# A change to a kernel

A Trainium2 kernel in raw Bass for eight cores. Each change is traced through the code before it is run; then its result is given, and at the end why.

## The inputs

From the reference program:

~~~python
D_MODEL = 1024
BATCH = 8
SEQ = 8192
DEPTH = 1
DEC_BATCH = 16
DEC_SEQ = 32
PAST_LEN = 1024
CHUNK = 64
EPS = 1e-6
D_INNER = 2 * D_MODEL
M_HEAD_DIM = 64
M_HEADS = D_INNER // M_HEAD_DIM
M_GROUPS = 4
M_HPG = M_HEADS // M_GROUPS
D_STATE = 128
CONV_W = 4
CONV_DIM = D_INNER + 2 * M_GROUPS * D_STATE
A_HEADS = 16
A_KV = 4
A_REP = A_HEADS // A_KV
A_HEAD_DIM = 64
A_WIDTH = A_HEADS * A_HEAD_DIM
WINDOW = 128
BAND = WINDOW // CHUNK
ROT_DIM = A_HEAD_DIM // 4
ROPE_THETA = 500000.0
ATTN_ROWS = min(WINDOW, PAST_LEN)
D_FF = 2816
IN_SIZES = (D_INNER, CONV_DIM, M_HEADS, A_WIDTH, A_KV * A_HEAD_DIM, A_KV * A_HEAD_DIM, D_MODEL, D_MODEL)
D_IN_PROJ = sum(IN_SIZES)
IN_SPLITS = tuple(int(s) for s in np.cumsum(IN_SIZES)[:-1])
def setup_inputs(seed: int = 0) -> dict:
    key = jax.random.key(seed)
    ks = iter(jax.random.split(key, 32))
    f32 = jnp.float32
    def nrm(shape, scale):
        return jax.random.normal(next(ks), shape, f32) * scale
    def gain(shape):
        return 1.0 + nrm(shape, 0.02)
    dt_u = jax.random.uniform(next(ks), (DEPTH, M_HEADS), f32)
    dt0 = jnp.exp(dt_u * (math.log(0.1) - math.log(0.001)) + math.log(0.001))
    dt_bias = dt0 + jnp.log(-jnp.expm1(-dt0))
    a_log = jnp.log(jax.random.uniform(next(ks), (DEPTH, M_HEADS), f32, minval=1.0, maxval=16.0))
    return {
        'x_prompt': nrm((BATCH, SEQ, D_MODEL), 1.0),
        'x_sample': nrm((DEC_BATCH, DEC_SEQ, D_MODEL), 1.0),
        'state_conv': nrm((DEPTH, DEC_BATCH, CONV_W - 1, CONV_DIM), 1.0),
        'state_ssm': nrm((DEPTH, DEC_BATCH, M_HEADS, M_HEAD_DIM, D_STATE), 0.1),
        'cache_k': nrm((DEPTH, DEC_BATCH, ATTN_ROWS, A_KV, A_HEAD_DIM), 1.0),
        'cache_v': nrm((DEPTH, DEC_BATCH, ATTN_ROWS, A_KV, A_HEAD_DIM), 1.0),
        'ffn1_pre_g': gain((DEPTH, D_MODEL)),
        'ffn1_w_gu': nrm((DEPTH, D_MODEL, 2 * D_FF), D_MODEL ** -0.5),
        'ffn1_w_down': nrm((DEPTH, D_FF, D_MODEL), D_FF ** -0.5),
        'ffn1_post_g': gain((DEPTH, D_MODEL)),
        'mix_pre_g': gain((DEPTH, D_MODEL)),
        'w_in': nrm((DEPTH, D_MODEL, D_IN_PROJ), D_MODEL ** -0.5),
        'conv_w': nrm((DEPTH, CONV_W, CONV_DIM), CONV_W ** -0.5),
        'conv_b': nrm((DEPTH, CONV_DIM), 0.02),
        'dt_bias': dt_bias,
        'a_log': a_log,
        'd_skip': gain((DEPTH, M_HEADS)),
        'm_norm_g': gain((DEPTH, D_INNER)),
        'attn_sink': nrm((DEPTH, A_HEADS), 1.0),
        'w_br_m': nrm((DEPTH, D_INNER, D_MODEL), D_INNER ** -0.5),
        'w_br_a': nrm((DEPTH, A_WIDTH, D_MODEL), A_WIDTH ** -0.5),
        'w_o': nrm((DEPTH, D_MODEL, D_MODEL), D_MODEL ** -0.5),
        'mix_post_g': gain((DEPTH, D_MODEL)),
        'ffn2_pre_g': gain((DEPTH, D_MODEL)),
        'ffn2_w_gu': nrm((DEPTH, D_MODEL, 2 * D_FF), D_MODEL ** -0.5),
        'ffn2_w_down': nrm((DEPTH, D_FF, D_MODEL), D_FF ** -0.5),
        'ffn2_post_g': gain((DEPTH, D_MODEL)),
    }
~~~

## The kernel

This version passes the check below. Parts that the changes do not touch are left out, as marked.

~~~python
import contextlib
import math
import numpy as np
import ml_dtypes
import concourse.bass as bass
import concourse.mybir as mybir
from concourse.bass_utils import run_bass_kernel_spmd
F32 = mybir.dt.float32
BF16 = mybir.dt.bfloat16
AF = mybir.ActivationFunctionType
ALU = mybir.AluOpType
AX = mybir.AxisListType
P = 128
D = 1024
DFF = 2816
DI = 2048
CONV = 3072
NH = 32
HP = 64
NS = 128
NG = 4
KC = 8
FC = 22
DINP = 8736
EPS = 1e-6
PAST_LEN = 1024
ROT = 16
THETA = 500000.0
OFF_Z, OFF_XBC, OFF_DT, OFF_Q, OFF_K, OFF_V, OFF_GM, OFF_GA = 0, 2048, 5120, 5152, 6176, 6432, 6688, 7712
ENGS = ("pe", "act", "dve", "pool", "sp")
class Buf:
    __slots__ = ("name", "last_w", "readers", "excl")
    def __init__(self, name="", pending=None):
        self.name = name
        self.excl = False
        self.last_w = None
        self.readers = list(pending) if pending else []
# ... lines 38 to 41 left out
class DmaKey:
    def __init__(self, sem, grouped=False):
        self.sem = sem
        self.n = 0
        self.grouped = grouped
PE_GHZ = 2.4
SEM_NS = 70.0
DMA_BPNS = 300.0
CAST_BPNS = 95.0
TABLE_NS = 1400.0
NONPE = {"mix": 0.5}
BOOST = {"ffn": 0.0}
HEAD = {"ringA": 0.3, "ringB": 0.3, "xio": 0.3, "cast": 100.0, "mix": 0.05}
WINDOW = {"cast": 100000, "ringA": 100, "ringB": 100, "xio": 100, "mix": 600, "ffn": 600}
TABS = {
# ... lines 57 to 59 left out
def hpush(h, x):
    h.append(x)
    i = len(h) - 1
    while i > 0:
        p = (i - 1) >> 1
        if h[p] <= x:
            break
        h[i] = h[p]
        i = p
    h[i] = x
# ... lines 70 to 87 left out
def free_elems(ap):
    n = 1
    for d in ap.shape[1:]:
        n *= d
    return n
class Rec:
    def __init__(self, nc):
        self.nc = nc
        self.ops = []
        self.lane = "mix"
        self.cyc = 0
        self.streams = {e: [] for e in ENGS}
        self.sems = {e: nc.alloc_semaphore("sem_" + e) for e in ENGS}
        self.final_keys = []
    def key(self, name, grouped=False):
        self.nk = getattr(self, "nk", 0) + 1
        return DmaKey(self.nc.alloc_semaphore("dk%d_%s" % (self.nk, name)), grouped)
    def op(self, eng, method, reads, writes, *args, key=None, **kwargs):
        o = Op()
        o.eng = eng
        o.fn = (method, args, kwargs)
        o.key = key
        o.is_dma = key is not None
        o.sig = False
        o.count = None
        o.seq = len(self.ops)
        o.lane = self.lane
        o.cyc = self.cyc
        o.users = []
        o.vc = None
        if key is not None:
            key.n += 1
            o.ord = key.n
        deps = {}
        ex = [b for b in reads if b.excl]
        if ex:
            writes = list(writes) + [b for b in ex if b not in writes]
        def add(d, kind):
            if d is o:
                return
            w = d.is_dma or not (d.eng == eng and not o.is_dma and eng == "pe")
            c = deps.get(d.seq)
            if c is None or (w and not c[1]):
                deps[d.seq] = (d, w)
        for b in reads:
            if b.last_w is not None:
                add(b.last_w, "raw")
        for b in writes:
            if b.last_w is not None:
                add(b.last_w, "waw")
            for r in b.readers:
                add(r, "war")
        o.deps = list(deps.values())
        for b in reads:
            b.readers.append(o)
        for b in writes:
            b.last_w = o
            b.readers = []
        self.cost(o)
        self.ops.append(o)
        return o
# ... lines 149 to 167 left out
        src = kw.get("in_", kw.get("in0", out))
# ... lines 169 to 188 left out
    @staticmethod
    def pending(bufs):
        out = {}
        for b in bufs:
            for d in ([b.last_w] if b.last_w is not None else []) + b.readers:
                out[d.seq] = d
        return list(out.values())
# ... lines 196 to 226 left out
        def push(o):
            if pos[o.seq] >= oldest[o.lane] + WINDOW[o.lane]:
                hpush(parked[o.lane], (pos[o.seq], o.seq))
            else:
                hpush(future[o.eng], (o.ready, o.seq))
# ... lines 232 to 326 left out
    def emit(self):
# ... lines 328 to 336 left out
        while left:
            moved = False
            for e in names:
                st = self.streams[e]
                while heads[e] < len(st):
# ... lines 342 to 389 left out
                    moved = True
            assert moved
        for e in ENGS:
            c = 0
            for o in self.streams[e]:
                if o.sig and not o.is_dma:
                    c += 1
                    o.count = c
        sems = self.sems
        def runner(en):
            def f(e):
                for o in self.streams[en]:
# ... lines 402 to 407 left out
                    attach = None
                    if items and not o.is_dma:
                        attach = items.pop(0)
                    for s, v in items:
                        e.wait_ge(s, v)
                    m, a, kw = o.fn
                    ins = getattr(e, m)(*a, **kw)
                    if attach is not None:
                        ins._wait_ge(attach[0], attach[1])
                    if o.is_dma:
                        ins.then_inc(o.key.sem, 16)
                    elif o.sig:
                        ins.then_inc(sems[en], 1)
                if en == "sp":
                    for k in self.final_keys:
                        if k.n > 0:
                            e.wait_ge(k.sem, 16 * k.n)
            return f
        with nc.Block() as blk:
            blk.tensor(runner("pe"))
            blk.scalar(runner("act"))
            blk.vector(runner("dve"))
            blk.gpsimd(runner("pool"))
            blk.sync(runner("sp"))
class TT:
    def __init__(self, ap, nb=1, name=""):
        self.ap = ap
        self.span = None
        self.b = [Buf(name) for _ in range(nb)]
    def renew(self, pending):
        self.b = [Buf("", pending) for _ in self.b]
def prod(xs):
    r = 1
    for x in xs:
        r *= x
    return r
class Blk:
    pass
class Tile:
    pass
class Seq:
    pass
DN_GROUPS = ((0, 8), (8, 8), (16, 6))
NPS_MIX = 4
NXB = 4
VW = 72
def build(n_prompt, NB, n_samp=2, samp_len=32, stages="all"):
    nc = bass.Bass("TRN2", target_bir_lowering=False)
    R = Rec(nc)
    TMAX = 128 * NB
    nt = n_prompt // TMAX
    assert nt * TMAX == n_prompt
    NPOSX = n_prompt + n_samp * samp_len
    def din(name, shape, dt=F32):
        return nc.dram_tensor(name, list(shape), dt, kind="ExternalInput").ap()
    def dout(name, shape, dt=F32):
        return nc.dram_tensor(name, list(shape), dt, kind="ExternalOutput").ap()
    xp = din("xp", [n_prompt, D])
    xs = din("xs", [n_samp * samp_len, D])
    st_conv = din("st_conv", [n_samp, 3, CONV])
    st_ssm = din("st_ssm", [n_samp, DI, NS])
    ck = din("ck", [n_samp, 128, 256])
    cv = din("cv", [n_samp, 128, 256])
    w_gu = [din("w_gu1", [D, 2 * DFF]), din("w_gu2", [D, 2 * DFF])]
    w_dn = [din("w_dn1", [DFF, D]), din("w_dn2", [DFF, D])]
    w_in = din("w_in", [D, DINP])
    w_brm = din("w_brm", [DI, D])
    w_bra = din("w_bra", [D, D])
    w_o = din("w_o", [D, D])
    NPAR = PAR["_n"]
    params_d = din("params", [P, NPAR])
    NCB = CB["_n"]
# ... lines 480 to 483 left out
    conv_p = dout("conv_p", [3, CONV])
    ssm_p = dout("ssm_p", [DI, NS])
    rows_p = min(128, n_prompt)
    k_p = dout("k_p", [rows_p, 256])
    v_p = dout("v_p", [rows_p, 256])
    conv_s = dout("conv_s", [n_samp, 3, CONV])
    ssm_s = dout("ssm_s", [n_samp, DI, NS])
    k_s = dout("k_s", [n_samp * samp_len, 256])
    v_s = dout("v_s", [n_samp * samp_len, 256])
    def out_key(name):
        k = R.key(name)
        R.final_keys.append(k)
        return k
    def sb(name, shape, dt=F32):
        return nc.alloc_sbuf_tensor(name, list(shape), dt)
    def tt(name, shape, dt=F32, nb=1):
        t = sb(name, shape, dt)
        return TT(t[:], nb, name)
    class Arena:
        def __init__(self, name, nbytes):
            self.t = sb(name, [P, nbytes // 2], BF16)
            self.nbytes = nbytes
            self.off = 0
            self.hi = 0
        def carve(self, shape, dt, nb=1, name=""):
            nel = prod(shape[1:])
            esz = 2 if dt == BF16 else 4
            nbytes = (nel * esz + 31) // 32 * 32
            assert self.off + nbytes <= self.nbytes, (name, self.off, nbytes, self.nbytes)
            a = self.t[:, self.off // 2:(self.off + nel * esz) // 2]
            self.off += nbytes
            self.hi = max(self.hi, self.off)
            if dt == F32:
                a = a.bitcast(F32)
            if len(shape) == 3:
                a = a.rearrange("p (a b) -> p a b", b=shape[2])
            elif len(shape) == 4:
                a = a.rearrange("p (a b c) -> p a b c", b=shape[2], c=shape[3])
            t_ = TT(a, nb, name)
            t_.span = (self.off - nbytes, self.off)
            return t_
# ... lines 525 to 529 left out
    def pv(name):
        o, n = PAR[name]
        return par.ap[:, o:o + n]
    def cv_(name):
        o, n = CB[name]
        return cbf.ap[:, o:o + n]
# ... lines 536 to 556 left out
    class PsPool:
        def __init__(self):
            self.banks = []
            for i in range(8):
                t = nc.alloc_psum_tensor("ps%d" % i, [P, 512], F32)
                tb = TT(t[:], 1, "ps%d" % i)
                tb.bf = t[:].bitcast(BF16)
                tb.b[0].excl = True
                tb.home = "mix" if i < NPS_MIX else "ffn"
                self.banks.append(tb)
            self.free = {h: [x for x in self.banks if x.home == h] for h in ("mix", "ffn")}
        def next(self):
            return self.free[R.lane].pop(0)
        def rel(self, *bs):
            for b in bs:
                self.free[b.home].append(b)
    psum = PsPool()
    @contextlib.contextmanager
    def lane(name):
        was = R.lane
        R.lane = name
        yield
        R.lane = was
    SLOT = 4096
    units = {}
    unit_defs = {}
    NCK = 12
    cast_keys = [R.key("cast%d" % i) for i in range(NCK)]
    cast_dummy = [Buf("castd%d" % i) for i in range(NCK)]
    cast_i = [0]
    unit_order = []
    def def_unit(name, n, srcs, grp):
        unit_defs[name] = (n, srcs, grp)
        unit_order.append(name)
    def make_unit(name):
        n, srcs, grp = unit_defs[name]
        d = nc.dram_tensor("wb_" + name, [P, n], BF16, kind="Internal").ap()
        bs = []
        for dv, src in srcs:
            b = Buf(name)
            ci = cast_i[0] % NCK
            cast_i[0] += 1
            with lane("cast"):
                R.op("pool", "dma_start", [], [b, cast_dummy[ci]], out=dv(d), in_=src, key=cast_keys[ci])
            bs.append(b)
        units[name] = (d, bs, n)
    def get_unit(name):
        return units[name]
    def kcview(w, c0, ncols):
        return w.rearrange("(kc p) n -> p kc n", p=P)[:, :, c0:c0 + ncols]
    def v3(k):
        return lambda d: d.rearrange("p (k n) -> p k n", k=k)
    for f in range(2):
        wg = w_gu[f].rearrange("(kc p) (gu x) -> p kc gu x", p=P, gu=2)
        for u in range(11):
            srcs = []
            for gu in range(2):
                srcs.append(((lambda gu: lambda d: d.rearrange("p (kc gu x) -> p kc gu x", kc=KC, gu=2)[:, :, gu, :])(gu),
                             wg[:, :, gu, 2 * u * 128:2 * u * 128 + 256]))
            def_unit("gu%d_%d" % (f, u), KC * 512, srcs, "gu%d" % f)
        wd = w_dn[f].rearrange("(kc p) n -> p kc n", p=P)
        for half in range(2):
            for gi, (k0, nk) in enumerate(DN_GROUPS):
                def_unit("dn%d_%d_%d" % (f, half, gi), nk * 512, [(v3(nk), wd[:, k0:k0 + nk, half * 512:(half + 1) * 512])], "dn%d" % f)
    for u in range(6):
        def_unit("xbc%d" % u, KC * 512, [(v3(KC), kcview(w_in, OFF_XBC + u * 512, 512))], "win_a")
# ... lines 623 to 640 left out
    for u in range(2):
        def_unit("wo%d" % u, KC * 512, [(v3(KC), kcview(w_o, u * 512, 512))], "wo")
    def prepass(seq):
        for name in seq:
            if name not in units:
                make_unit(name)
    def ffn_unit_seq(f):
        s_ = []
        for u in range(11):
            s_.append("gu%d_%d" % (f, u))
        for half in range(2):
            for gi in range(3):
                s_.append("dn%d_%d_%d" % (f, half, gi))
        return s_
    def mix_unit_seq():
        s_ = []
        for u in range(6):
            s_.append("xbc%d" % u)
        s_.append("dtv")
        for u in range(4):
            s_.append("z%d" % u)
        for u in range(2):
            s_.append("q%d" % u)
        s_.append("kdup")
        for u in range(4):
            s_.append(("gm%d" if u % 2 == 0 else "ga%d") % (u // 2))
        for u in range(4):
            s_.append("brm%d" % u)
        for u in range(2):
            s_.append("bra%d" % u)
        for u in range(2):
            s_.append("wo%d" % u)
        return s_
    class WStream:
        def __init__(self, name, nslot):
            self.seq = []
            self.lane = "ring" + name
            self.issued = 0
            self.cons = 0
            self.nslot = nslot
            self.look = nslot - 1
            self.ring = [tt("wslot%s%d" % (name, i), [P, SLOT], BF16) for i in range(nslot)]
            self.keys = [R.key("ring%s%d" % (name, i)) for i in range(nslot)]
        def _issue(self):
            i = self.issued
            d, bs, n = get_unit(self.seq[i])
            slot = self.ring[i % self.nslot]
            with lane(self.lane):
                R.op("sp", "dma_start", bs, slot.b, out=slot.ap[:, 0:n], in_=d, key=self.keys[i % self.nslot])
            self.issued += 1
        def acquire(self, name, hold=0):
            i = self.cons
            assert self.seq[i] == name, (self.seq[i], name)
            while self.issued < min(len(self.seq), i + 1 + self.look - hold):
                self._issue()
            self.cons += 1
            return self.ring[i % self.nslot]
    tiles = []
    prompt = Seq()
    samp = [Seq() for _ in range(n_samp)]
    for t in range(nt):
        tl = Tile()
        tl.blocks = []
        for b in range(NB):
            k = Blk()
            k.n = 128
            k.seq = prompt
            k.pos0 = (t * NB + b) * 128
            k.first = (k.pos0 == 0)
            k.last = (k.pos0 + 128 == n_prompt)
            k.is_samp = False
            tl.blocks.append(k)
        r0 = t * TMAX
        tl.src = xp[r0:r0 + TMAX, :].rearrange("(b p) d -> p b d", p=128)
        tl.dst = yp[r0:r0 + TMAX, :].rearrange("(b p) d -> p b d", p=128)
        tl.runs = [(prompt, 0, TMAX)]
        tl.cscol = r0
        tl.is_samp = False
        tiles.append(tl)
    tl = Tile()
    tl.blocks = []
    for b in range(n_samp):
# ... lines 723 to 725 left out
        k.pos0 = PAST_LEN
        k.first = True
        k.last = True
        k.is_samp = True
        k.sidx = b
        tl.blocks.append(k)
    tl.src = xs.rearrange("(b p) d -> p b d", p=samp_len)
    tl.dst = ys.rearrange("(b p) d -> p b d", p=samp_len)
    tl.runs = [(samp[b], b * samp_len, samp_len) for b in range(n_samp)]
    tl.cscol = n_prompt
    tl.is_samp = True
    tiles.append(tl)
    for tl in tiles:
        c = 0
        for bi, k in enumerate(tl.blocks):
            k.col0 = c
            k.bi = bi
            c += k.n
        tl.T = c
        tl.n = tl.blocks[0].n
        tl.nb = len(tl.blocks)
    prepass(ffn_unit_seq(0) + mix_unit_seq() + ffn_unit_seq(1))
    wsA = WStream("A", 3)
    wsB = WStream("B", 2)
    NBX = max(NB, n_samp)
    x_bufs = [tt("x%d" % i, [P, NBX, D], F32, nb=NBX) for i in range(NXB)]
    x_keys = [R.key("x%d" % i) for i in range(NXB)]
    xst_keys = [out_key("xst%d" % i) for i in range(NXB)]
    xnT = tt("xnT", [P, KC, TMAX], BF16, nb=NBX)
    uT = tt("uT", [P, KC, TMAX], BF16, nb=NBX)
    hT = tt("hT", [P, FC, TMAX], BF16, nb=FC)
    sg = [tt("sg%d" % i, [P, TMAX], F32) for i in range(2)]
    class Scr:
        def __init__(self, nm, width):
            self.junk = tt("junk" + nm, [P, width], BF16)
            self.etmp = tt("etmp" + nm, [P, 512], F32)
            self.stat = [tt("stat%s%d" % (nm, i), [P, 8], F32) for i in range(4)]
            self.i = 0
        def new_stat(self):
            s_ = self.stat[self.i % 4]
            self.i += 1
            return s_
    scrA = Scr("A", 2048)
    scrB = Scr("B", 1024)
    def load_x(ti):
        tl = tiles[ti]
        xb = x_bufs[ti % NXB]
        with lane("xio"):
            R.op("sp", "dma_start", [], xb.b, out=xb.ap[0:tl.n, 0:tl.nb, :], in_=tl.src, key=x_keys[ti % NXB])
    def store_x(ti):
        tl = tiles[ti]
        xb = x_bufs[ti % NXB]
        with lane("xio"):
            R.op("sp", "dma_start", xb.b, [], out=tl.dst, in_=xb.ap[0:tl.n, 0:tl.nb, :], key=xst_keys[ti % NXB])
    def rstd_from(ssq_ap, n, st, col, dim, extra, eps=EPS):
        e2 = float(extra) ** 2
        c = st.ap[0:n, col:col + 1]
        R.op("pool", "tensor_scalar", st.b, st.b, out=c, in0=ssq_ap, scalar1=1.0 / (dim * e2), scalar2=eps / e2, op0=ALU.mult, op1=ALU.add)
        R.op("pool", "tensor_tensor", st.b + dconst.b, st.b, out=c, in0=c, in1=dconst.ap[0:n, 48:49], op=ALU.pow)
    def norm_T(tl, xb, g_ap, dst, scr):
        for k in tl.blocks:
            n = k.n
            st = scr.new_stat()
            junk = scr.junk
            xin = xb.ap[0:n, k.bi, :]
            xbb = [xb.b[k.bi]]
            R.op("act", "activation", xbb, junk.b + st.b, out=junk.ap[0:n, 0:D], in_=xin, func=AF.Square, accum_out=st.ap[0:n, 0:1])
            rstd_from(st.ap[0:n, 0:1], n, st, 1, D, 1.0)
            xn = junk.ap[0:n, 0:1024]
            R.op("act", "activation", xbb + st.b, junk.b, out=xn, in_=xin, func=AF.Copy, scale=st.ap[0:n, 1:2])
            ps = psum.next()
            ptv = ps.bf.rearrange("p (a b) -> p a b", b=128)
            for kc in range(KC):
                R.op("pe", "transpose", junk.b + cbf.b, ps.b, ptv[:, kc, 0:n], junk.ap[0:n, kc * 128:(kc + 1) * 128], ident[0:n, 0:n])
            R.op("dve", "tensor_tensor", ps.b + par.b, [dst.b[k.bi]], out=dst.ap[:, :, k.col0:k.col0 + n], in0=ptv[:, :, 0:n],
                 in1=g_ap.unsqueeze(2).to_broadcast([P, KC, n]), op=ALU.mult)
            psum.rel(ps)
    def post_norm_add(xb, k, accs, g_ap, scale, scr, eps=EPS):
        n = k.n
        st = scr.new_stat()
        junk = scr.junk
        for h in range(2):
            R.op("act", "activation", accs[h].b, junk.b + st.b, out=junk.ap[0:n, h * 512:(h + 1) * 512], in_=accs[h].ap[0:n, :], func=AF.Square,
                 accum_out=st.ap[0:n, h:h + 1])
        R.op("dve", "tensor_tensor", st.b, st.b, out=st.ap[0:n, 2:3], in0=st.ap[0:n, 0:1], in1=st.ap[0:n, 1:2], op=ALU.add)
        rstd_from(st.ap[0:n, 2:3], n, st, 3, D, scale, eps)
        for h in range(2):
            et = scr.etmp
            R.op("dve", "scalar_tensor_tensor", accs[h].b + st.b + par.b, et.b, out=et.ap[0:n, :], in0=accs[h].ap[0:n, :], scalar=st.ap[0:n, 3:4],
                 in1=g_ap[0:n, h * 512:(h + 1) * 512], op0=ALU.mult, op1=ALU.mult)
            xsl = xb.ap[0:n, k.bi, h * 512:(h + 1) * 512]
            R.op("pool", "tensor_tensor", et.b + [xb.b[k.bi]], [xb.b[k.bi]], out=xsl, in0=et.ap[0:n, :], in1=xsl, op=ALU.add)
    def ffn_norm(tl, xb, f):
        norm_T(tl, xb, gpre[f], xnT, scrB)
    def ffn_up(tl, xb, f):
        T = tl.T
        for u in range(11):
            slot = wsB.acquire("gu%d_%d" % (f, u))
            wv = slot.ap.rearrange("p (kc gu jj c) -> p kc gu jj c", kc=KC, gu=2, jj=2)
            for jj in range(2):
                j = 2 * u + jj
                gps = psum.next()
                ups = psum.next()
                for gu, ps in ((0, gps), (1, ups)):
                    for kc in range(KC):
                        R.op("pe", "matmul", slot.b + xnT.b[0:tl.nb], ps.b, ps.ap[:, 0:T], lhsT=wv[:, kc, gu, jj, :], rhs=xnT.ap[:, kc, 0:T],
                             start=(kc == 0), stop=(kc == KC - 1))
                s = sg[j % 2]
                R.op("act", "activation", gps.b, s.b, out=s.ap[:, 0:T], in_=gps.ap[:, 0:T], func=AF.Tanh, scale=0.5)
                R.op("dve", "scalar_tensor_tensor", gps.b + s.b, s.b, out=s.ap[:, 0:T], in0=s.ap[:, 0:T], scalar=1.0, in1=gps.ap[:, 0:T],
                     op0=ALU.add, op1=ALU.mult)
                R.op("dve", "scalar_tensor_tensor", ups.b + s.b, [hT.b[j]], out=hT.ap[:, j, 0:T], in0=s.ap[:, 0:T], scalar=0.5, in1=ups.ap[:, 0:T],
                     op0=ALU.mult, op1=ALU.mult)
                psum.rel(gps, ups)
    def ffn_down(tl, xb, f):
        accs = [[psum.next() for _ in tl.blocks] for _ in range(2)]
        for half in range(2):
            for gi, (k0, nk) in enumerate(DN_GROUPS):
                slot = wsB.acquire("dn%d_%d_%d" % (f, half, gi))
                wv = slot.ap[:, 0:nk * 512].rearrange("p (k n) -> p k n", k=nk)
                for kk in range(nk):
                    kc = k0 + kk
                    for k in tl.blocks:
                        R.op("pe", "matmul", slot.b + [hT.b[kc]], accs[half][k.bi].b, accs[half][k.bi].ap[0:k.n, :],
                             lhsT=hT.ap[:, kc, k.col0:k.col0 + k.n], rhs=wv[:, kk, :], start=(kc == 0), stop=(kc == FC - 1))
        for k in tl.blocks:
            a2 = [accs[0][k.bi], accs[1][k.bi]]
            post_norm_add(xb, k, a2, gpost[f], 0.5, scrB)
            psum.rel(*a2)
    do_mix = stages in ("all", "mix")
    if do_mix:
        for si, s in enumerate([prompt] + samp):
            s.halo = tt("halo%d" % si, [P, 24, 3], F32)
        hbufs = [(tt("hTa", [P, DI], F32, nb=4), tt("hTa_bf", [P, DI], BF16, nb=4))]
        prompt.h, prompt.hbf = hbufs[0]
        for i, s in enumerate(samp):
            s.h, s.hbf = hbufs[0]
        kT_all = tt("kT_all", [P, 4, (NB + 1) * 128], BF16, nb=NB + 1)
        v_all = tt("v_all", [P, NB + 1, 4, VW], BF16, nb=NB + 1)
        R.op("pool", "memset", [], prompt.halo.b, prompt.halo.ap, 0.0)
        R.op("pool", "memset", [], prompt.h.b, prompt.h.ap, 0.0)
        R.op("pool", "memset", [], prompt.hbf.b, prompt.hbf.ap, 0.0)
        R.op("pool", "memset", [], v_all.b, v_all.ap, 1.0)
        mx = Arena("mx", MX_BYTES[NB])
        ymT = mx.carve([P, 16, TMAX], BF16, nb=NBX, name="ymT")
        PREW = max(3 + TMAX, n_samp * (3 + samp_len))
        pre = [mx.carve([P, PREW], F32, name="pre") for _ in range(2)]
        acc = [mx.carve([P, TMAX], F32, name="acc") for _ in range(2)]
        xc = [mx.carve([P, TMAX], BF16, name="xc") for _ in range(2)]
        xh_tok = mx.carve([P, NBX, DI], BF16, nb=NBX, name="xh_tok")
        B_tok = mx.carve([P, NBX, 512], BF16, nb=NBX, name="B_tok")
        BT = mx.carve([P, 4, TMAX], BF16, name="BT")
        CT = mx.carve([P, 4, TMAX], BF16, name="CT")
        dtw = mx.carve([P, NBX, 32], F32, nb=NBX, name="dtw")
        dtA = mx.carve([P, NBX, 32], BF16, nb=NBX, name="dtA")
        base = mx.off
        zs = mx.carve([P, NBX, DI], BF16, nb=NBX, name="zs")
        xdt = mx.carve([P, 1024], BF16, nb=2, name="xdt")
        xdtw = mx.carve([P, 1024], BF16, nb=2, name="xdtw")
        rhs1 = [mx.carve([P, 8, 128], BF16, name="rhs1") for _ in range(2)]
        xd = mx.carve([P, 1024], BF16, nb=2, name="xd")
        Eb = [mx.carve([P, 8, 128], BF16, name="E") for _ in range(2)]
        Gm = [mx.carve([P, 8, 128], BF16, name="G") for _ in range(2)]
        cbm = mx.carve([P, 4, 128], BF16, name="cbm")
        t1 = [mx.carve([P, 512], F32, name="t1") for _ in range(1)] * 2
        t2 = [mx.carve([P, 512], F32, name="t2") for _ in range(2)]
        eacs = mx.carve([P, 64], F32, name="eacs")
        SSDB = [zs, xdt, xdtw] + rhs1 + [xd] + Eb + Gm + [cbm, t1[0]] + t2 + [eacs]
        yg = tt("yg", [P, DI], F32, nb=4)
        yn = scrA.junk
        hstage_ap = yg.ap.rearrange("p (c n) -> p c n", n=128)
        kvout0 = scrA.etmp.ap[:, 0:256], scrA.etmp.b
        kvout1 = scrA.etmp.ap[:, 256:512], scrA.etmp.b
        cs = tt("cs_sb", [P, 2, TMAX], F32)
        mx.off = base
        gates = [mx.carve([P, 8, TMAX], BF16, nb=8, name="gate%d" % i) for i in range(2)]
        qT = mx.carve([P, 8, TMAX], BF16, nb=8, name="qT")
        attnT = mx.carve([P, 8, TMAX], BF16, nb=NBX, name="attnT")
        rt1 = [mx.carve([P, TMAX], F32, name="rt1") for _ in range(2)]
        rt2 = [mx.carve([P, TMAX], F32, name="rt2") for _ in range(2)]
        qb = [mx.carve([P, TMAX], BF16, name="qb") for _ in range(2)]
        den = [mx.carve([P, 8], F32, name="den") for _ in range(2)]
        mid_ = mx.off
        mixf = mx.carve([P, 8, TMAX], F32, nb=8, name="mixf")
        mx.off = mid_
        PT = [mx.carve([P, 4, 128], BF16, name="PT") for _ in range(4)]
        attn_tok = [mx.carve([P, 1024], BF16, name="attn_tok") for _ in range(2)]
        mx.off = base
        krot_f = mx.carve([P, 4, 128], F32, name="krot_f")
        bt = rt1
        mixedT = qT
        ATTB = [krot_f, qT, attnT] + rt1 + rt2 + qb + den + PT + attn_tok
        arena_all = SSDB + ATTB + gates + [mixf]
        cs_key = R.key("cs")
        misc_keys = {}
        def misc_out(name, reads, **kw):
            k = out_key("o_" + name)
            R.op("sp", "dma_start", reads, [], key=k, **kw)
        def enter(to):
            was = [(t_.span, t_.b) for t_ in arena_all]
            for t_ in to:
                lo, hi = t_.span
                t_.renew(Rec.pending([b for (l, h), bs in was if l < hi and lo < h for b in bs]))
        def bc3(ap2, a, b_):
            return ap2.unsqueeze(2).to_broadcast([ap2.shape[0], a, b_])
        def bcm(ap2, a, b_):
            return ap2.unsqueeze(1).to_broadcast([ap2.shape[0], a, b_])
        def lkey(nm):
            return R.key(nm)
        def load_halo(k):
            s = k.seq
            for r in range(3):
                R.op("sp", "dma_start", [], s.halo.b, out=s.halo.ap[:, :, r], in_=st_conv[k.sidx, r].rearrange("(c p) -> p c", p=P),
                     key=lkey("lh%d_%d" % (k.sidx, r)), allow_slow_non_contiguous=True)
        def load_seq_state_ssm(k):
            s = k.seq
            b = k.sidx
            R.op("sp", "dma_start", [], yg.b, out=hstage_ap, in_=st_ssm[b].rearrange("(c p) n -> p c n", p=P), key=lkey("ls%d" % b))
            for c4 in range(4):
                ps = psum.next()
                pv4 = ps.ap.rearrange("p (a b) -> p a b", b=128)
                for cc in range(4):
                    c = c4 * 4 + cc
                    R.op("pe", "transpose", [yg.b[c4]] + par.b, ps.b, pv4[:, cc, :], hstage_ap[:, c, :], identf)
                R.op("act", "activation", ps.b, [s.h.b[c4]], out=s.h.ap[:, c4 * 512:(c4 + 1) * 512], in_=ps.ap, func=AF.Copy)
                R.op("dve", "tensor_scalar", ps.b, [s.hbf.b[c4]], out=s.hbf.ap[:, c4 * 512:(c4 + 1) * 512], in0=ps.ap, scalar1=1.0, scalar2=None, op0=ALU.mult)
                psum.rel(ps)
        def load_seq_state_kv(k):
            b = k.sidx
            ckf = rt1[b % 2]
            cvf = rt2[b % 2]
            assert TMAX >= 256
            R.op("sp", "dma_start", [], ckf.b, out=ckf.ap[:, 0:256], in_=ck[b], key=lkey("lk%d" % b))
            R.op("sp", "dma_start", [], cvf.b, out=cvf.ap[:, 0:256], in_=cv[b], key=lkey("lv%d" % b))
            kd = attn_tok[b % 2]
            kdv = kd.ap[:, 0:512].rearrange("p (j t c) -> p j t c", j=4, t=2)
            for dd in range(2):
                R.op("dve", "tensor_copy", ckf.b, kd.b, out=kdv[:, :, dd, :], in_=ckf.ap[:, 0:256].rearrange("p (j c) -> p j c", c=64))
            ps = psum.next()
            ptv = ps.bf.rearrange("p (a b) -> p a b", b=128)
            for j in range(4):
                R.op("pe", "transpose", kd.b + cbf.b, ps.b, ptv[:, j, :], kd.ap[:, j * 128:(j + 1) * 128], ident)
            R.op("act", "activation", ps.b, [kT_all.b[0]], out=kT_all.ap[:, :, 0:128], in_=ptv[:, 0:4, :], func=AF.Copy)
            psum.rel(ps)
            R.op("act", "activation", cvf.b, [v_all.b[0]], out=v_all.ap[:, 0, :, 0:64], in_=cvf.ap[:, 0:256].rearrange("p (j c) -> p j c", c=64),
                 func=AF.Copy)
        def store_seq_state(k):
# ... lines 973 to 990 left out
        def m1_xbc(tl):
            T = tl.T
# ... lines 993 to 997 left out
            def views(c):
                pr = pre[c % 2]
                prv = pr.ap[:, 0:nruns * W3].rearrange("p (r w) -> p r w", w=W3)
                ac = acc[c % 2]
                acv = ac.ap[:, 0:T].rearrange("p (r w) -> p r w", w=ln)
                if c < 16:
                    dap, dbufs = xc[c % 2].ap[:, 0:T], xc[c % 2].b
                elif c < 20:
                    dap, dbufs = BT.ap[:, c - 16, 0:T], BT.b
                else:
                    dap, dbufs = CT.ap[:, c - 20, 0:T], CT.b
                return pr, prv, ac, acv, dap, dbufs
# ... lines 1010 to 1028 left out
            def s2(c):
                pr, prv, ac, acv, dap, dbufs = views(c)
                for j in range(3):
                    R.op("dve", "scalar_tensor_tensor", pr.b + par.b + ac.b, ac.b, out=acv, in0=prv[:, :, j:j + ln],
                         scalar=convw[:, c * 4 + j:c * 4 + j + 1], in1=acv, op0=ALU.mult, op1=ALU.add)
                R.op("act", "activation", ac.b + par.b, dbufs, out=dap, in_=ac.ap[:, 0:T], func=AF.Silu)
# ... lines 1035 to 1092 left out
        def m3_ssd(tl, k, mid=None):
            L = k.n
# ... lines 1095 to 1112 left out
            def stA(g):
                r1 = rhs1[g % 2]
                E = Eb[g % 2]
# ... lines 1116 to 1136 left out
            def stB(g):
                E = Eb[g % 2]
                G_ = Gm[g % 2]
# ... lines 1140 to 1157 left out
            def stC(g):
                S_ps = psum.next()
                R.op("pe", "matmul", [B_tok.b[bi], xdtw.b[g % 2]], S_ps.b, S_ps.ap[:, :], lhsT=B_tok.ap[0:L, bi, g * 128:(g + 1) * 128],
                     rhs=xdtw.ap[0:L, (g % 2) * 512:(g % 2 + 1) * 512], start=True, stop=True)
                hsl = s.h.ap[:, g * 512:(g + 1) * 512]
                R.op("pool", "tensor_tensor", [s.h.b[g]] + eacs.b, [s.h.b[g]], out=v3_(hsl), in0=v3_(hsl), in1=bc3(decay[:, 8 * g:8 * g + 8], 8, 64), op=ALU.mult)
                R.op("dve", "tensor_tensor", [s.h.b[g]] + S_ps.b, [s.h.b[g]], out=hsl, in0=S_ps.ap[:, :], in1=hsl, op=ALU.add)
                psum.rel(S_ps)
                R.op("act", "activation", [s.h.b[g]], [s.hbf.b[g]], out=s.hbf.ap[:, g * 512:(g + 1) * 512], in_=hsl, func=AF.Copy)
# ... lines 1167 to 1174 left out
        def m3_norm(tl, k):
            L = k.n
# ... lines 1177 to 1191 left out
        def rope(ps, T, i, dst_ap, dst_bufs, kout_j=None):
            q_b = qb[i % 2]
            a1 = rt1[i % 2]
            a2 = rt2[i % 2]
            R.op("act", "activation", ps.b, q_b.b, out=q_b.ap[:, 0:T], in_=ps.ap[:, 0:T], func=AF.Copy)
            sw = psum.next()
            R.op("pe", "matmul", q_b.b + cbf.b, sw.b, sw.ap[:, 0:T], lhsT=rm, rhs=q_b.ap[:, 0:T], start=True, stop=True)
            R.op("dve", "tensor_tensor", ps.b + cs.b, a1.b, out=a1.ap[:, 0:T], in0=ps.ap[:, 0:T], in1=cs.ap[:, 0, 0:T], op=ALU.mult)
            R.op("dve", "tensor_tensor", sw.b + cs.b, a2.b, out=a2.ap[:, 0:T], in0=sw.ap[:, 0:T], in1=cs.ap[:, 1, 0:T], op=ALU.mult)
            psum.rel(sw)
            return a1, a2
        def m4_qkv(tl):
            T = tl.T
# ... lines 1205 to 1317 left out
        def m4_save_prev(tl):
            if tl.is_samp:
                return
            R.op("act", "activation", [kT_all.b[NB]], [kT_all.b[0]], out=kT_all.ap[:, :, 0:128], in_=kT_all.ap[:, :, NB * 128:(NB + 1) * 128], func=AF.Copy)
            R.op("pool", "tensor_copy", [v_all.b[NB]], [v_all.b[0]], out=v_all.ap[:, 0, :, :], in_=v_all.ap[:, NB, :, :])
        def m5_gates(tl):
            T = tl.T
# ... lines 1325 to 1337 left out
        def m5_merge(tl, xb):
            T = tl.T
# ... lines 1340 to 1352 left out
            for u in range(2):
# ... lines 1354 to 1367 left out
                yield
            slots = [wsA.acquire("wo%d" % half, half) for half in range(2)]
            for k in tl.blocks:
                a2 = [psum.next(), psum.next()]
                for half in range(2):
                    wv = slots[half].ap.rearrange("p (k n) -> p k n", k=KC)
                    for kc in range(KC):
                        R.op("pe", "matmul", slots[half].b + [mixedT.b[kc]], a2[half].b, a2[half].ap[0:k.n, :],
                             lhsT=mixedT.ap[:, kc, k.col0:k.col0 + k.n], rhs=wv[:, kc, :], start=(kc == 0), stop=(kc == KC - 1))
                post_norm_add(xb, k, a2, gpost["m"], 1.0, scrA, 4.0 * EPS)
                psum.rel(*a2)
        def front(tl, xb):
            norm_T(tl, xb, gpre["m"], uT, scrA)
            for k in tl.blocks:
                if k.is_samp:
                    load_halo(k)
            yield
            for _ in m1_xbc(tl):
                yield
        def middle(tl):
# ... lines 1388 to 1390 left out
            for k in tl.blocks:
                if k.is_samp:
                    load_seq_state_ssm(k)
                if k.is_samp or k.last:
                    if pk is not None:
                        m3_norm(tl, pk)
                    m3_ssd(tl, k)
                    m3_norm(tl, k)
                    pk = None
                else:
                    m3_ssd(tl, k, (lambda q: lambda: m3_norm(tl, q))(pk) if pk is not None else None)
                    pk = k
                if k.last:
                    store_seq_state(k)
            if pk is not None:
                m3_norm(tl, pk)
        def back(tl):
            enter(ATTB)
            m4_qkv(tl)
            for k in tl.blocks:
                if k.is_samp:
                    load_seq_state_kv(k)
                m4_attn(tl, k)
            m4_save_prev(tl)
            enter(gates + [mixf])
            m5_gates(tl)
    NT = len(tiles)
    FRONT = ["xbc%d" % u for u in range(6)]
    MERGE = ["brm0", "brm1", "brm2", "brm3", "bra0", "bra1", "wo0", "wo1"]
    MIDDLE = ["dtv", "z0", "z1", "z2", "z3", "q0", "q1", "kdup", "gm0", "ga0", "gm1", "ga1"]
    wsA.seq += FRONT
    for t in range(NT):
        wsA.seq += MIDDLE
        for i in range(6):
            if t + 1 < NT:
                wsA.seq.append(FRONT[i])
            wsA.seq.append(MERGE[i])
        wsA.seq += MERGE[6:]
    ffns = [(0, 0)]
    for t in range(NT):
        if t + 1 < NT:
            ffns.append((t + 1, 0))
        if t > 0:
            ffns.append((t - 1, 1))
    ffns.append((NT - 1, 1))
    for t, f in ffns:
        wsB.seq += ffn_unit_seq(f)
    fi = [0]
    normed = set()
    def run_norm(i):
        if i < len(ffns) and i not in normed:
            normed.add(i)
            t, f = ffns[i]
            ffn_norm(tiles[t], x_bufs[t % NXB], f)
    mixed = [-1]
    def run_ffn(t, f):
        i = fi[0]
        assert ffns[i] == (t, f)
        with lane("ffn"):
            run_norm(i)
            xb = x_bufs[t % NXB]
            ffn_up(tiles[t], xb, f)
            if i + 1 < len(ffns) and (ffns[i + 1][1] == 0 or mixed[0] >= ffns[i + 1][0]):
                run_norm(i + 1)
            ffn_down(tiles[t], xb, f)
        fi[0] += 1
    def run(*gens):
        live = list(gens)
        while live:
            for g in list(live):
                if next(g, True):
                    live.remove(g)
    R.cyc = -1
    load_x(0)
    load_x(1)
    run_ffn(0, 0)
    run(front(tiles[0], x_bufs[0]))
    for t in range(NT):
        R.cyc = t
        if t + 2 < NT:
            load_x(t + 2)
        if t + 1 < NT:
            run_ffn(t + 1, 0)
        if t > 0:
            run_ffn(t - 1, 1)
            store_x(t - 1)
        middle(tiles[t])
        back(tiles[t])
        mg = m5_merge(tiles[t], x_bufs[t % NXB])
        if t + 1 < NT:
            fr = front(tiles[t + 1], x_bufs[(t + 1) % NXB])
            next(fr)
            run(fr, mg)
        else:
            run(mg)
        mixed[0] = t
    R.cyc = NT
    run_ffn(NT - 1, 1)
    store_x(NT - 1)
    R.emit()
    return nc
MX_BYTES = {2: 62208, 4: 150 * 1024}
def _layout(entries):
    d = {}
    o = 0
    for name, n in entries:
        d[name] = (o, n)
        o += n
    d["_n"] = o
    return d
PAR = _layout([("gpre1", 8), ("gpre2", 8), ("gmix", 8), ("gmn", 16), ("convw", 96), ("convb", 24),
               ("gpost1", 1024), ("gpost2", 1024), ("gpostm", 1024), ("dtb", 32), ("alog", 32), ("dskip", 32),
               ("sink", 16), ("identf", 128), ("negcol", 2)])
CB = _layout([("ident", 128), ("tri", 128), ("trs", 128), ("ones", 128), ("rm", 128)])
def pack_params(inp):
    a = np.zeros((P, PAR["_n"]), np.float32)
    def put(name, v):
        o, n = PAR[name]
        a[:, o:o + n] = v
    def chunked(v):
        return np.asarray(v, np.float32).reshape(-1, P).T
    def bc(v):
        return np.broadcast_to(np.asarray(v, np.float32).reshape(1, -1), (P, np.asarray(v).size))
# ... lines 1514 to 1535 left out
    def put(name, v):
        o, n = CB[name]
        a[:, o:o + n] = v.reshape(P, n)
# ... lines 1539 to 1565 left out
N_CORES = 8
NB_DEFAULT = 2
# ... lines 1568 to 1573 left out
    cs = np.stack([np.concatenate([cos_t, cos_t[:, n_prompt:]], axis=1), np.concatenate([sin_t, sin_t[:, n_prompt:]], axis=1)], axis=1)
    cs = np.ascontiguousarray(cs, dtype=np.float32)
# ... lines 1576 to 1607 left out
def kernel(**inputs):
    n_prompt = int(np.asarray(inputs["x_prompt"]).shape[1])
    n_cores = int(np.asarray(inputs["x_prompt"]).shape[0])
    nc = build(n_prompt, NB_DEFAULT)
    maps = make_in_maps(inputs, n_prompt, n_cores)
    res = run_bass_kernel_spmd(nc, maps, core_ids=list(range(n_cores)))
    return gather(res.results, n_prompt, n_cores)
~~~

## The check

Each version is built for the chip and then run in the instruction-level simulator with its race detector on. The run must end, and the outputs must be finite and agree with the reference within bounds. A version can fail by a data race, a semaphore race, a deadlock, NaN or inf, wrong values, a read of memory that it has not written, or a refusal by the build. The simulator fills memory that was never written with NaN and refuses most reads of bytes that still belong to an earlier tile.

## Change 1, to the kernel above

~~~diff
--- before.py
+++ after.py
@@ -450,6 +450,7 @@
 DN_GROUPS = ((0, 8), (8, 8), (16, 6))
 NPS_MIX = 4
 NXB = 4
+PRO = 9
 VW = 72
 def build(n_prompt, NB, n_samp=2, samp_len=32, stages="all"):
     nc = bass.Bass("TRN2", target_bir_lowering=False)
@@ -671,6 +672,24 @@
         for u in range(2):
             s_.append("wo%d" % u)
         return s_
+    res = {}
+    def make_resident(name, slot):
+        n, srcs, grp = unit_defs[name]
+        d = nc.dram_tensor("wb_" + name, [P, n], BF16, kind="Internal").ap()
+        for dv, src in srcs:
+            ci = cast_i[0] % NCK
+            cast_i[0] += 1
+            with lane("cast"):
+                R.op("pool", "dma_start", [], slot.b + [cast_dummy[ci]], out=dv(slot.ap[:, 0:n]), in_=src, key=cast_keys[ci])
+        res[name] = slot
+        units[name] = (d, [Buf(name)], n)
+    def keep_resident(name):
+        d, bs, n = units[name]
+        with lane("xio"):
+            R.op("sp", "dma_start", res[name].b, bs, out=d, in_=res[name].ap[:, 0:n], key=keep_keys[len(kept) % 4])
+        kept.append(name)
+    keep_keys = [R.key("keep%d" % i) for i in range(4)]
+    kept = []
     class WStream:
         def __init__(self, name, nslot):
             self.seq = []
@@ -744,20 +763,26 @@
         tl.T = c
         tl.n = tl.blocks[0].n
         tl.nb = len(tl.blocks)
-    prepass(ffn_unit_seq(0) + mix_unit_seq() + ffn_unit_seq(1))
     wsA = WStream("A", 3)
     wsB = WStream("B", 2)
     NBX = max(NB, n_samp)
+    NPRO = min(PRO, nt)
+    mx = Arena("mx", MX_BYTES[NB])
+    static = []
+    def cv_tt(name, shape, dt=F32, nb=1):
+        t = mx.carve(shape, dt, nb, name)
+        static.append(t)
+        return t
     x_bufs = [tt("x%d" % i, [P, NBX, D], F32, nb=NBX) for i in range(NXB)]
     x_keys = [R.key("x%d" % i) for i in range(NXB)]
     xst_keys = [out_key("xst%d" % i) for i in range(NXB)]
     xnT = tt("xnT", [P, KC, TMAX], BF16, nb=NBX)
-    uT = tt("uT", [P, KC, TMAX], BF16, nb=NBX)
+    uT = cv_tt("uT", [P, KC, TMAX], BF16, nb=NBX)
     hT = tt("hT", [P, FC, TMAX], BF16, nb=FC)
     sg = [tt("sg%d" % i, [P, TMAX], F32) for i in range(2)]
     class Scr:
-        def __init__(self, nm, width):
-            self.junk = tt("junk" + nm, [P, width], BF16)
+        def __init__(self, nm, width, mk):
+            self.junk = mk("junk" + nm, [P, width], BF16)
             self.etmp = tt("etmp" + nm, [P, 512], F32)
             self.stat = [tt("stat%s%d" % (nm, i), [P, 8], F32) for i in range(4)]
             self.i = 0
@@ -765,21 +790,41 @@
             s_ = self.stat[self.i % 4]
             self.i += 1
             return s_
-    scrA = Scr("A", 2048)
-    scrB = Scr("B", 1024)
+    scrA = Scr("A", 2048, cv_tt)
+    scrB = Scr("B", 1024, tt)
+    x1_d = nc.dram_tensor("x1_d", [NPRO * TMAX, D], F32, kind="Internal").ap()
+    x1_keys = [R.key("x1s%d" % i) for i in range(NXB)]
+    x1_done = {}
     def load_x(ti):
         tl = tiles[ti]
         xb = x_bufs[ti % NXB]
+        src = tl.src
+        rd = []
+        if ti in x1_done:
+            src, rd = x1_done[ti]
         with lane("xio"):
-            R.op("sp", "dma_start", [], xb.b, out=xb.ap[0:tl.n, 0:tl.nb, :], in_=tl.src, key=x_keys[ti % NXB])
+            R.op("sp", "dma_start", rd, xb.b, out=xb.ap[0:tl.n, 0:tl.nb, :], in_=src, key=x_keys[ti % NXB])
+    def spill_x(ti):
+        xb = x_bufs[ti % NXB]
+        dst = x1_d[ti * TMAX:(ti + 1) * TMAX, :].rearrange("(b p) d -> p b d", p=128)
+        b = Buf("x1")
+        with lane("xio"):
+            R.op("sp", "dma_start", xb.b, [b], out=dst, in_=xb.ap, key=x1_keys[ti % NXB])
+        x1_done[ti] = (dst, [b])
     def store_x(ti):
         tl = tiles[ti]
         xb = x_bufs[ti % NXB]
         with lane("xio"):
             R.op("sp", "dma_start", xb.b, [], out=tl.dst, in_=xb.ap[0:tl.n, 0:tl.nb, :], key=xst_keys[ti % NXB])
+    pro = [False]
     def rstd_from(ssq_ap, n, st, col, dim, extra, eps=EPS):
         e2 = float(extra) ** 2
         c = st.ap[0:n, col:col + 1]
+        if pro[0]:
+            R.op("dve", "tensor_scalar", st.b, st.b, out=c, in0=ssq_ap, scalar1=1.0 / (dim * e2), scalar2=eps / e2, op0=ALU.mult, op1=ALU.add)
+            R.op("act", "activation", st.b, st.b, out=c, in_=c, func=AF.Sqrt)
+            R.op("dve", "reciprocal", st.b, st.b, out=c, in_=c)
+            return
         R.op("pool", "tensor_scalar", st.b, st.b, out=c, in0=ssq_ap, scalar1=1.0 / (dim * e2), scalar2=eps / e2, op0=ALU.mult, op1=ALU.add)
         R.op("pool", "tensor_tensor", st.b + dconst.b, st.b, out=c, in0=c, in1=dconst.ap[0:n, 48:49], op=ALU.pow)
     def norm_T(tl, xb, g_ap, dst, scr):
@@ -814,13 +859,15 @@
             R.op("dve", "scalar_tensor_tensor", accs[h].b + st.b + par.b, et.b, out=et.ap[0:n, :], in0=accs[h].ap[0:n, :], scalar=st.ap[0:n, 3:4],
                  in1=g_ap[0:n, h * 512:(h + 1) * 512], op0=ALU.mult, op1=ALU.mult)
             xsl = xb.ap[0:n, k.bi, h * 512:(h + 1) * 512]
-            R.op("pool", "tensor_tensor", et.b + [xb.b[k.bi]], [xb.b[k.bi]], out=xsl, in0=et.ap[0:n, :], in1=xsl, op=ALU.add)
+            R.op("dve" if pro[0] else "pool", "tensor_tensor", et.b + [xb.b[k.bi]], [xb.b[k.bi]], out=xsl, in0=et.ap[0:n, :], in1=xsl, op=ALU.add)
+    def ffn_w(name):
+        return res[name] if pro[0] else wsB.acquire(name)
     def ffn_norm(tl, xb, f):
         norm_T(tl, xb, gpre[f], xnT, scrB)
     def ffn_up(tl, xb, f):
         T = tl.T
         for u in range(11):
-            slot = wsB.acquire("gu%d_%d" % (f, u))
+            slot = ffn_w("gu%d_%d" % (f, u))
             wv = slot.ap.rearrange("p (kc gu jj c) -> p kc gu jj c", kc=KC, gu=2, jj=2)
             for jj in range(2):
                 j = 2 * u + jj
@@ -841,7 +888,7 @@
         accs = [[psum.next() for _ in tl.blocks] for _ in range(2)]
         for half in range(2):
             for gi, (k0, nk) in enumerate(DN_GROUPS):
-                slot = wsB.acquire("dn%d_%d_%d" % (f, half, gi))
+                slot = ffn_w("dn%d_%d_%d" % (f, half, gi))
                 wv = slot.ap[:, 0:nk * 512].rearrange("p (k n) -> p k n", k=nk)
                 for kk in range(nk):
                     kc = k0 + kk
@@ -856,17 +903,14 @@
     if do_mix:
         for si, s in enumerate([prompt] + samp):
             s.halo = tt("halo%d" % si, [P, 24, 3], F32)
-        hbufs = [(tt("hTa", [P, DI], F32, nb=4), tt("hTa_bf", [P, DI], BF16, nb=4))]
+        hbufs = [(cv_tt("hTa", [P, DI], F32, nb=4), cv_tt("hTa_bf", [P, DI], BF16, nb=4))]
         prompt.h, prompt.hbf = hbufs[0]
         for i, s in enumerate(samp):
             s.h, s.hbf = hbufs[0]
-        kT_all = tt("kT_all", [P, 4, (NB + 1) * 128], BF16, nb=NB + 1)
-        v_all = tt("v_all", [P, NB + 1, 4, VW], BF16, nb=NB + 1)
-        R.op("pool", "memset", [], prompt.halo.b, prompt.halo.ap, 0.0)
-        R.op("pool", "memset", [], prompt.h.b, prompt.h.ap, 0.0)
-        R.op("pool", "memset", [], prompt.hbf.b, prompt.hbf.ap, 0.0)
-        R.op("pool", "memset", [], v_all.b, v_all.ap, 1.0)
-        mx = Arena("mx", MX_BYTES[NB])
+        kT_all = cv_tt("kT_all", [P, 4, (NB + 1) * 128], BF16, nb=NB + 1)
+        v_all = cv_tt("v_all", [P, NB + 1, 4, VW], BF16, nb=NB + 1)
+        YG = cv_tt("yg", [P, DI], F32, nb=4)
+        CS = cv_tt("cs_sb", [P, 2, TMAX], F32)
         ymT = mx.carve([P, 16, TMAX], BF16, nb=NBX, name="ymT")
         PREW = max(3 + TMAX, n_samp * (3 + samp_len))
         pre = [mx.carve([P, PREW], F32, name="pre") for _ in range(2)]
@@ -891,12 +935,12 @@
         t2 = [mx.carve([P, 512], F32, name="t2") for _ in range(2)]
         eacs = mx.carve([P, 64], F32, name="eacs")
         SSDB = [zs, xdt, xdtw] + rhs1 + [xd] + Eb + Gm + [cbm, t1[0]] + t2 + [eacs]
-        yg = tt("yg", [P, DI], F32, nb=4)
+        yg = YG
         yn = scrA.junk
         hstage_ap = yg.ap.rearrange("p (c n) -> p c n", n=128)
         kvout0 = scrA.etmp.ap[:, 0:256], scrA.etmp.b
         kvout1 = scrA.etmp.ap[:, 256:512], scrA.etmp.b
-        cs = tt("cs_sb", [P, 2, TMAX], F32)
+        cs = CS
         mx.off = base
         gates = [mx.carve([P, 8, TMAX], BF16, nb=8, name="gate%d" % i) for i in range(2)]
         qT = mx.carve([P, 8, TMAX], BF16, nb=8, name="qT")
@@ -916,6 +960,7 @@
         mixedT = qT
         ATTB = [krot_f, qT, attnT] + rt1 + rt2 + qb + den + PT + attn_tok
         arena_all = SSDB + ATTB + gates + [mixf]
+        static += [ymT] + pre + acc + xc + [xh_tok, B_tok, BT, CT, dtw, dtA]
         cs_key = R.key("cs")
         misc_keys = {}
         def misc_out(name, reads, **kw):
@@ -1426,14 +1471,14 @@
                 wsA.seq.append(FRONT[i])
             wsA.seq.append(MERGE[i])
         wsA.seq += MERGE[6:]
-    ffns = [(0, 0)]
+    ffns = [(t, 0) for t in range(NPRO)]
     for t in range(NT):
-        if t + 1 < NT:
+        if NPRO <= t + 1 < NT:
             ffns.append((t + 1, 0))
         if t > 0:
             ffns.append((t - 1, 1))
     ffns.append((NT - 1, 1))
-    for t, f in ffns:
+    for t, f in ffns[NPRO:]:
         wsB.seq += ffn_unit_seq(f)
     fi = [0]
     normed = set()
@@ -1460,16 +1505,54 @@
             for g in list(live):
                 if next(g, True):
                     live.remove(g)
+    slots = wsA.ring + wsB.ring
+    off = 0
+    for name in ffn_unit_seq(0):
+        n = unit_defs[name][0]
+        if len(res) < len(slots):
+            slot = slots[len(res)]
+        else:
+            assert off + 2 * n <= mx.nbytes
+            slot = TT(mx.t[:, off // 2:off // 2 + n], 1, name)
+            slot.span = (off, off + 2 * n)
+            off += 2 * n
+        make_resident(name, slot)
+    prepass(mix_unit_seq() + ffn_unit_seq(1))
+    pro[0] = True
+    R.cyc = -NPRO
+    load_x(0)
+    if NPRO > 1:
+        load_x(1)
+    for t in range(NPRO):
+        R.cyc = t - NPRO
+        if t + 2 < NPRO:
+            load_x(t + 2)
+        run_ffn(t, 0)
+        spill_x(t)
+        if t >= 1:
+            for name in ffn_unit_seq(0)[(t - 1) * 3:t * 3]:
+                keep_resident(name)
+    for name in ffn_unit_seq(0):
+        if name not in kept:
+            keep_resident(name)
+    pro[0] = False
     R.cyc = -1
+    over = [(r_.span, r_.b) for r_ in res.values() if r_.span]
+    for t_ in static + arena_all:
+        lo, hi = t_.span
+        t_.renew(Rec.pending([b for (l, h), bs in over if l < hi and lo < h for b in bs]))
+    R.op("pool", "memset", [], prompt.halo.b, prompt.halo.ap, 0.0)
+    R.op("pool", "memset", [], prompt.h.b, prompt.h.ap, 0.0)
+    R.op("pool", "memset", [], prompt.hbf.b, prompt.hbf.ap, 0.0)
+    R.op("pool", "memset", [], v_all.b, v_all.ap, 1.0)
     load_x(0)
     load_x(1)
-    run_ffn(0, 0)
     run(front(tiles[0], x_bufs[0]))
     for t in range(NT):
         R.cyc = t
         if t + 2 < NT:
             load_x(t + 2)
-        if t + 1 < NT:
+        if NPRO <= t + 1 < NT:
             run_ffn(t + 1, 0)
         if t > 0:
             run_ffn(t - 1, 1)
@@ -1489,7 +1572,7 @@
     store_x(NT - 1)
     R.emit()
     return nc
-MX_BYTES = {2: 62208, 4: 150 * 1024}
+MX_BYTES = {2: 62208 + 35520, 4: 150 * 1024}
 def _layout(entries):
     d = {}
     o = 0
~~~

### Trace

1. The hunks in order.
 - `PRO = 9`: a count.
 - `res`, `make_resident`, `keep_resident`: casts into SBUF slots, copies from them to `wb_*`, four `keep_keys`.
 - The prepass call moves. `mx` is made earlier, with `static`, `cv_tt` and `NPRO`.
 - `uT` and `junkA` go into the arena.
 - `x1_d`, `x1_keys`, `spill_x`; `load_x` may read `x1_d`.
 - `rstd_from` and the residual add switch engine under `pro[0]`; `ffn_w` picks the resident slot.
 - `hTa`, `hTa_bf`, `kT_all`, `v_all`, `yg`, `cs_sb` go into the arena; the memsets move later; `static` is extended.
 - `ffns` and `wsB.seq` change; a prologue of nine tiles is added, then the renewal and memsets; the loop guard changes; the arena grows by 35520.

2. Space. The moved tiles in bytes per partition: uT 8·256·2 = 4096, junkA 4096, hTa 8192, hTa_bf 4096, kT_all 4·384·2 = 3072, v_all 3·4·72·2 = 1728, yg 8192, cs 2·256·4 = 2048. The sum is 35520, exactly the growth, and every size is a multiple of 32. The standalone tiles vanish by the same amount, so total SBUF does not grow. All are carved before `base = mx.off`, so `mx.off = base` does not overlay them.

3. Resident slots. `ffn_unit_seq(0)` gives 11 gu and 6 dn units, 17 in all. Five go to the rings (gu0 to gu4, 4096 elements, the full slot). Twelve go to the arena: gu5 to gu10 take 6·8192 = 49152; dn takes 2·(8192+8192+6144) = 45056. The total is 94208, under 62208+35520 = 97728, so the assert holds.

4. Could a prologue tile use the arena while weights sit there? The FFN path uses xnT, hT, sg, scrB and x_bufs. `scrB = Scr("B", 1024, tt)` keeps its junk outside the arena, and etmp and stat are `tt` in both. No conflict.

5. Do the later arena users wait for the weights? `over` collects the spans and Bufs of the residents that have a span, and every tile in `static + arena_all` is renewed with the pending ops of overlapping ones: the casts, the matmuls and the keep copies. The memsets of h, hbf and v_all follow the renewal. `yn` and `cs` alias TT objects, whose `.b` is read at call time; `kvout0` captures only etmp's Bufs, which are not renewed. A later `enter` passes on pending ops from `arena_all`. Ring slots keep their Bufs, so `_issue` sees the same readers. `middle` is partly left out, but the renewal above precedes it.

6. The x traffic. With nt = 32, NPRO = 9. In the prologue, x0 and x1 are loaded, and trip t loads t+2. Trip 2 loads tile 4 into buffer 0, whose readers include `spill_x(0)`; in `add`, `w` is true for any DMA, so it waits. Spill 4 reuses x1 key 0 but needs load 4, which waited for spill 0, so that key is chained. The main `load_x(0)` overwrites tile 8's buffer after its spill and reads `x1_d` with `rd` = its Buf. Tile 9 is loaded at t = 7 from `tl.src`, into buffer 1, after `store_x(5)` at t = 6.

7. FFN order. `ffns` starts (0,0)..(8,0), then (0,1) at t=1, up to (6,1) at t=7, then (9,0), (7,1) at t=8. The loop runs the same pairs through `NPRO <= t + 1 < NT`. After (8,0) the next is (0,1), and `mixed[0]` is -1, so its norm is not run early. After (6,1) the norm of tile 9 runs early, and tile 9 is loaded in that trip. `wsB.seq` from `ffns[NPRO:]` matches the acquires.

8. New operands. VectorE mult/add and reciprocal on a [n,1] fp32 SBUF column are ordinary; Sqrt is a ScalarE function. Reciprocal of Sqrt(ssq/(dim·e2)+eps/e2) equals the former power, assuming `dconst` column 48 holds −0.5. The residual add on VectorE has both inputs starting at partition 0. `cost` and `TABS` are left out, so their handling of Sqrt is not judged.

9. The casts. Each uses `cast_keys[ci]` and also writes `cast_dummy[ci]`. The second cast on a key therefore has a WAW on the first and waits for it. That chains all users of one cast semaphore, residents included.

10. The keeps. `key=keep_keys[len(kept) % 4]` with `R.op("sp", "dma_start", res[name].b, bs, ...)`. The reads are the resident slot and the write is a fresh `Buf(name)`; there is no dummy. By trips: t=1 keeps units 0,1,2 on keys 0,1,2; t=2 keeps 3,4,5 on keys 3,0,1; t=3 keeps 6,7,8 on keys 2,3,0; t=6 keeps 15,16 on keys 3,0. Key 0 thus carries units 0,4,8,12,16; key 1 carries 1,5,9,13. Is keep 4 ordered after the completion of keep 0? Its dependencies are the last write of gu4's slot, which is a cast, and its own fresh Buf. Neither leads to keep 0. Both issue from SP, but the Trainium skill's DMA page says completion is not FIFO per issuing engine and that DMAs through one engine are not ordered.

11. Who waits on a keep? gu0 lives in `wsA.ring[0]`; the first wsA `_issue` writes that slot and has a WAR on keep 0, whose ordinal on key 0 is 1. `uT` covers bytes 0 to 4096 and overlaps gu5, kept as ordinal 2 on key 1. The final wait prints as `16 * k.n`, so counts go by 16 per DMA; the lines of `runner` that form a dependency's value are left out, and 16·ord is the reading that `o.ord` and `grouped=False` give. So the wait for keep 0 is sem ≥ 16 while keeps 4, 8, 12, 16 may add to the same sem. Likewise ≥ 32 for keep 5 can be filled by keep 1 and part of keep 9.

12. Does another wait order them? A consumer also waits for the last prologue matmuls, but those depend on casts and not on keeps. `spill_x` touches x Bufs only. Nothing on SP waits for a keep before later keeps issue: the first such wait comes with the overwrites after tile 8, and the fifth user of key 0 is recorded at t=6. The skill's DMA page describes this case: two DMAs in flight sharing one semaphore can pass the earlier one's wait by early engine increments, and it asks for one semaphore per in-flight slot.

13. Are the values likely wrong in the run? The casts and tiles space the copies apart, so wrong data is improbable in practice; the fault is one of ordering that a detector finds without an unlucky timing. An overwrite of a slot being copied would be its data side, and depends on timing.

14. Weighing: space, FFN order, x chaining and arena renewal close. The unchained four-key rotation in `keep_resident` is the open fault: waits that increments of different DMAs can meet, on every schedule that issues the keeps back to back without waits. The expected failure is a semaphore race; the residual doubt is the left-out emit lines, which may treat shared keys specially.

Verdict before the run: it fails with a semaphore race (chance of passing: 27 in 100).

### Result

The version failed with a semaphore race.

~~~text
SemaphoreRace: Pool (I-91379) waits for semaphore $120 dk16_keep2 >= 32, which can be met by SP (I-97114) (incremented it to 16), SP (I-97124) (incremented it to 32) and also by SP (I-97136) (incremented it to 48), SP (I-97140) (incremented it to 64): on hardware the wait may pass after either.
~~~

## Trying a fix

Step 10 found this fault. `dk16_keep2` is `keep_keys[2]`, used by units 2, 6, 10 and 14, matching the counts 16, 32, 48 and 64. Pool's wait for 32 is likely the `hTa` memset over unit 6's bytes. A repair can order successive copies on each key.

~~~diff
--- before.py
+++ after.py
@@ -687,7 +687,8 @@
         d, bs, n = units[name]
         with lane("xio"):
-            R.op("sp", "dma_start", res[name].b, bs, out=d, in_=res[name].ap[:, 0:n], key=keep_keys[len(kept) % 4])
+            R.op("sp", "dma_start", res[name].b, bs + [keep_dummy[len(kept) % 4]], out=d, in_=res[name].ap[:, 0:n], key=keep_keys[len(kept) % 4])
         kept.append(name)
     keep_keys = [R.key("keep%d" % i) for i in range(4)]
+    keep_dummy = [Buf("keepd%d" % i) for i in range(4)]
     kept = []
     class WStream:
~~~

The shared dummy gives each keep a write-after-write wait on the previous keep of its key, so increments 48 and 64 come after the count of 32 has landed. No semaphore or SBUF byte is added, and each new edge points to an earlier record, so no cycle arises. The x, spill and cast keys are already chained. The remaining doubt is a second fault, such as wrong values or a race beyond the memsets, that this stop may have hidden. Chance of passing: 77 in 100.

The patched version passed the check.

The run confirms that chaining the copies on each key removes the race and that no second fault shows in the simulator; the patched version was not run on a chip. The patch cures the fault: a copy is issued after the earlier copy on its key has completed, so a later increment cannot fill an earlier wait. It gives up the overlap of copies that share a key. That the waiting operation is the `hTa` memset stays a likely reading.

## Why change 1 failed

The deciding rule is in the message and in the Trainium skill's DMA page: two DMAs in flight on one semaphore can pass the earlier one's wait. Before the change no such copies existed: the casts wrote `wb_*` directly, and `cast_dummy` chained the users of each cast key. On a chip the memset could overwrite weights still being copied to `wb_gu0_6`. The harm needs the copies to overlap, and was not run.

The trace in hindsight. The forecast was right, by the real cause. Steps 10 to 12 decided it. The message shows key 2, where the trace worked keys 0 and 1; the fault is the same.

Step 11 is false in "can be filled by keep 1 and part of keep 9": keep 1 gives 16 and part of one copy less than 16, so reaching 32 also takes increments of keep 5 or keep 13, or all of keep 9.

Step 11 read the left-out lines of `runner` as 16·ord; the message's 32, taken as the wait for a second copy, agrees with it. Step 13's spacing of the copies and step 8's `dconst` value rested on guesses. The patched version settles the space, Sqrt and renewal doubts for the simulator.

To carry over. When a change adds DMAs that rotate over a few completion semaphores, check every wait for a middle count: each later increment of that semaphore must be ordered after the increments that the wait counts, or after the wait itself.
